# A change to a kernel

A Trainium2 kernel in raw Bass. Each change is traced through the code before it is run; then its result is given, and at the end why.

## The inputs

From the reference program:

~~~python
D_MODEL = 1024
BATCH = 1
SEQ = 128
DEPTH = 1
DEC_BATCH = 1
DEC_SEQ = 1024
PAST_LEN = 128
GRID_W = 64
D_MIX = D_MODEL
D_POOL = D_MIX // 2
POOL_WINDOWS = (2, 4, 8, 16)
POOL_GROUP = D_POOL // len(POOL_WINDOWS)
D_SSM = D_MIX - D_POOL
SSM_P = 16
SSM_G = D_SSM // SSM_P
SSM_N = 64
D_FF = 4 * D_MODEL
EPS = 1e-6
kernel_name = "hybrid_pool_s5_dit_prefix_step"
F32 = jnp.float32
_drawn_inputs = setup_inputs
def setup_inputs(seed: int = 0) -> dict:
    key = jax.random.key(seed)
    ks = iter(jax.random.split(key, 40))
    def nrm(shape, scale):
        return jax.random.normal(next(ks), shape, F32) * scale
    n_idx = jnp.arange(SSM_N, dtype=F32)
    return {
        "x_prompt": nrm((BATCH, SEQ, D_MODEL), 1.0),
        "x_sample": nrm((DEC_BATCH, DEC_SEQ, D_MODEL), 1.0),
        "state_ssm": nrm((DEC_BATCH, DEPTH, 2, SSM_G, SSM_N, 2), 0.3),
        "c": nrm((DEC_BATCH, D_MODEL), 1.0),
        "c_ctx": nrm((D_MODEL,), 1.0),
        "norm_mix": 1.0 + nrm((DEPTH, D_MODEL), 0.02),
        "norm_mlp": 1.0 + nrm((DEPTH, D_MODEL), 0.02),
        "w_ada": nrm((DEPTH, D_MODEL, 6 * D_MODEL), 0.5 * D_MODEL ** -0.5),
        "b_ada": nrm((DEPTH, 6 * D_MODEL), 0.02),
        "w_in": nrm((DEPTH, D_MODEL, D_MIX), D_MODEL ** -0.5),
        "w_out": nrm((DEPTH, D_MIX, D_MODEL), D_MIX ** -0.5),
        "pool_w": nrm((DEPTH, len(POOL_WINDOWS), POOL_GROUP, POOL_GROUP), POOL_GROUP ** -0.5),
        "pool_scale": 1.0 + nrm((DEPTH, D_POOL), 0.1),
        "ssm_a_re": -0.5 + nrm((DEPTH, 2, SSM_G, SSM_N), 0.01),
        "ssm_a_im": math.pi * n_idx + nrm((DEPTH, 2, SSM_G, SSM_N), 0.01),
        "ssm_log_dt": jax.random.uniform(next(ks), (DEPTH, 2, SSM_G), F32,
                                         math.log(1e-3), math.log(1e-1)),
        "ssm_b_re": nrm((DEPTH, 2, SSM_G, SSM_N, SSM_P), (0.5 / SSM_P) ** 0.5),
        "ssm_b_im": nrm((DEPTH, 2, SSM_G, SSM_N, SSM_P), (0.5 / SSM_P) ** 0.5),
        "ssm_c_re": nrm((DEPTH, 2, SSM_G, SSM_P, SSM_N), (0.5 / SSM_N) ** 0.5),
        "ssm_c_im": nrm((DEPTH, 2, SSM_G, SSM_P, SSM_N), (0.5 / SSM_N) ** 0.5),
        "ssm_d": nrm((DEPTH, SSM_G, SSM_P), 1.0),
        "ssm_w_glu": nrm((DEPTH, D_SSM, D_SSM), D_SSM ** -0.5),
        "w_mlp1": nrm((DEPTH, D_MODEL, D_FF), D_MODEL ** -0.5),
        "w_mlp2": nrm((DEPTH, D_FF, D_MODEL), D_FF ** -0.5),
        "norm_out": 1.0 + nrm((D_MODEL,), 0.02),
    }
def setup_inputs(seed=0):
    import zlib
    import numpy as np
    out = dict(_drawn_inputs(seed))
    spreads = {}
    factors = {'state_ssm': 4.738,
     'norm_mix': 3.119,
     'norm_mlp': 6.582,
     'pool_scale': 2.874,
     'ssm_a_re': 4.353,
     'ssm_c_re': 5.579,
     'ssm_c_im': 5.411,
     'norm_out': 2.856}
    for name, (base, spread) in spreads.items():
        noise = np.random.default_rng([zlib.crc32(name.encode()), seed]).standard_normal(out[name].shape)
        drawn = base * np.exp(spread * noise) if base else spread * noise
        out[name] = __import__('jax').numpy.asarray(drawn.astype(out[name].dtype))
    for name, factor in factors.items():
        out[name] = (out[name] * factor).astype(out[name].dtype)
    return out
~~~

## The kernel

This version passes the check below. Parts that the changes do not touch are left out, as marked.

~~~python
import concourse.bass as bass
from concourse import mybir
F32 = mybir.dt.float32
F32R = mybir.dt.float32r
ALU = mybir.AluOpType
ACT = mybir.ActivationFunctionType
P = 128
D = 1024
KB = D // P
LAT, CTX = 1024, 128
T = LAT + CTX
TT = T // P
TG = 384
NG = T // TG
L = 8
CL, CC = LAT // L, CTX // L
CH = CL + CC
G, N, SP = 32, 64, 16
Q = 2 * G
DFF = 4 * D
FC = 256
NFC = DFF // FC
ROWS, GW = 16, 64
EPS = 1e-6
MAGIC = 1.5 * 2.0 ** 23
TWO_PI = (6.28125, 1.93500518798828125e-3, 3.0199159819e-7)
PITCH = GW + 8
PADDED = 31 * PITCH + 8
CPAD = CTX + 16
KBYTE = 1024
RESERVED = 16 * KBYTE + 128
def build(nc, x_prompt, x_sample, state_ssm, c, c_ctx, norm_mix, norm_mlp, w_ada, b_ada, w_in, w_out, pool_w,
          pool_scale, ssm_a_re, ssm_a_im, ssm_log_dt, ssm_b_re, ssm_b_im, ssm_c_re, ssm_c_im, ssm_d,
          ssm_w_glu, w_mlp1, w_mlp2, norm_out, inv_count, y_prompt, y_sample, new_state):
    V, S, PE, GP = nc.vector, nc.scalar, nc.tensor, nc.gpsimd
    def at(name, shape, offset, dt=F32):
        return nc.alloc_sbuf_tensor_at(name, list(shape), dt, offset=offset)
    R_X, R_W, R_RAW, R_A, R_U, R_P, R_S, R_C = (RESERVED + k * 512 for k in (0, 144, 208, 240, 304, 340, 376, 395))
    XH = at("x_hi", [P, KB, T], R_X, F32R)
    XL = at("x_lo", [P, KB, T], R_X + 36 * KBYTE, F32R)
    WH = [at(f"w_hi{i}", [P, 1024], R_W + i * 8 * KBYTE, F32R) for i in range(4)]
    WL = [at(f"w_lo{i}", [P, 1024], R_W + i * 8 * KBYTE + 4 * KBYTE, F32R) for i in range(4)]
    RAW = [at(f"raw{i}", [P, 1024], R_RAW + i * 4 * KBYTE) for i in range(4)]
    XS = [at(f"x_tile{i}", [P, D], R_W + (16 + 4 * i) * KBYTE if i < 2 else R_A + 4 * (i - 1) * KBYTE) for i in range(TT)]
    B2 = at("b_bar_turned", [P, Q, SP], R_W + 24 * KBYTE)
    WB = at("to_state", [P, Q, P], R_A)
    SQ0 = at("square_dump0", [P, D], R_A)
    HT0 = [at(f"h_tile{i}", [P, KB, P], R_S + i * 4 * KBYTE) for i in range(2)]
    PROJ = [at(f"proj{i}", [P, T], R_U + 9 * KBYTE + i * 4608) for i in range(2)]
    POOL = at("pool_in", [P, 4, T], R_P)
    U = at("u_chunks", [P, G, CH], R_U)
    BX = at("b_re_im", [P, Q, SP], R_P)
    BY = at("b_im_re", [P, Q, SP], R_P + 4 * KBYTE)
    ROW0 = at("ada_row0", [2, 512], R_P + 8 * KBYTE)
    BIAS0 = at("ada_bias0", [1, 2048], R_P + 10 * KBYTE)
    small = [R_U]
    def tiny(name, shape):
        n = 4
        for x in shape[1:]:
            n *= x
        small[0] += (n + 31) // 32 * 32
        return at(name, shape, small[0] - (n + 31) // 32 * 32)
    VEC = tiny("vector_rows", [36, P])
    LDT = tiny("log_dt", [Q, 1])
    DT = tiny("dt", [Q, 1])
    AR, AI, EX, TH, KT, RT = (tiny(n, [Q, N]) for n in ("a_re", "a_im", "growth", "angle", "turns", "rest"))
    SR, SH, C0, NR, DEN, RD = (tiny(n, [Q, N]) for n in ("sine", "half_sine", "cosine", "nom", "den", "rden"))
    M1, M2, M3, M4 = (tiny(f"m{i}", [Q, N]) for i in range(4))
    TAB = tiny("tables", [Q, 4, P])
    ZR, ZS, ZT, ZU = (tiny(n, [P, Q]) for n in ("z_re", "z_im_signed", "z_re_signed", "z_im_neg"))
    ZI = tiny("z_im", [P, Q])
    SGN = tiny("sign", [P, 1])
    TB = tiny("b_tmp", [P, Q, SP])
    TW = [tiny(f"to_state_tmp{i}", [P, G, SP]) for i in range(2)]
    PT = [tiny(f"pow_tmp{i}", [P, 4, Q]) for i in range(2)]
    assert small[0] <= R_P
    B1 = at("b_bar", [P, Q, SP], R_C)
    PR = at("pow_re", [P, L + 1, Q], R_C + 4096)
    PI = at("pow_im", [P, L + 1, Q], R_C + 6400)
    ID = at("identity", [P, P], R_C + 8704)
    AQ = at("a8_im_signed", [P, Q], R_C + 9216)
    FIN = at("ctx_final", [P, Q], R_C + 9472)
    ADA = [at(f"ada_cols{i}", [P, 2, KB], R_C + 9728 + 64 * i) for i in range(4)]
    COL = at("vector_cols", [P, 36], R_C + 9984)
    EPSB = at("eps", [P, 1], R_C + 10144)
    CSG = at("c_sign", [P, 1], R_C + 10176)
    ONE = at("ones", [1, 2], R_C + 10208)
    STAT = [at(f"stat{i}", [P, TT], R_C + 10240 + 64 * i) for i in range(3)]
    H = at("states", [P, 2, G, CH], R_X)
    CA = at("from_state", [P, Q, P], R_X + 36 * KBYTE)
    ROW2 = at("ada_row2", [2, 512], R_X + 68 * KBYTE)
    BIAS2 = [at(f"ada_bias2_{i}", [1, 512], o) for i, o in enumerate((R_X + 70 * KBYTE, R_A, R_A + 30 * KBYTE))]
    C1 = at("c_signed", [P, Q, SP], R_W)
    C2 = at("c_turned", [P, Q, SP], R_W + 4 * KBYTE)
    PAD = [at(f"padded{i}", [P, PADDED + CPAD], o) for i, o in enumerate((R_W + 16 * KBYTE, R_S))]
    TP, TQ = (at(f"pair_{n}", [P, 2, 8, CH // 2], R_S + k * 4608) for k, n in enumerate("pq"))
    LOC = at("local", [P, G, P], R_W + 8 * KBYTE)
    o = R_W + 8 * KBYTE + 2 * 9536
    PS_, QS_, RS_ = (at(f"step_{n}", [P, 2, Q], o + 512 * k) for k, n in enumerate("pqr"))
    A2R, A2I = (at(f"a16_{n}", [P, Q], o + 4608 + 256 * k) for k, n in enumerate(("re", "im_signed")))
    DD = at("d_diag", [SP, G, SP], o + 1536)
    ST = at("state_rows", [Q, N, 2], o + 1536 + 2048)
    STR = at("state_rows_split", [Q, 2, N], o + 1536 + 2560)
    KK = at("kernels", [SP, G, 15, SP], R_A)
    CT = at("ca_tmp", [P, G, SP], R_A + 30 * KBYTE)
    CS = at("c_rows", [P, 8, 3, N], R_X + 36 * KBYTE)
    PWS = at("pool_w_sb", [P, 4, P], R_W + 24 * KBYTE)
    INV = at("inv_count_b", [P, T], R_W + 16 * KBYTE + 9536)
    Y = at("y_chunks", [P, G, CH], R_U)
    ACC = at("acc", [P, TT, D], R_A)
    o3 = R_A + 36 * KBYTE
    YR = at("y_rows", [P, 4, T], o3)
    YH = at("y_hi", [P, 4, TG], o3 + 18 * KBYTE, F32R)
    YL = at("y_lo", [P, 4, TG], o3 + 24 * KBYTE, F32R)
    STO = at("state_out", [Q, N, 2], R_S + 9216)
    SZ = [at(f"sigmoid{i}", [P, TG], o3 + 30 * KBYTE + 1536 * i) for i in range(2)]
    SO = at("ssm_out", [P, TG], o3 + 33 * KBYTE)
    GB = at("gate_b", [P, 2, D], R_C)
    FH = at("f_hi", [P, 2, T], o3, F32R)
    FL = at("f_lo", [P, 2, T], o3 + 9 * KBYTE, F32R)
    RL = [at(f"relu{i}", [P, TG], o3 + 18 * KBYTE + 1536 * i) for i in range(2)]
    FT = [at(f"f_tmp{i}", [P, TG], o3 + 21 * KBYTE + 1536 * i) for i in range(2)]
    BT = [at(f"gated{i}", [P, 512], o3 + 24 * KBYTE + 2048 * i) for i in range(4)]
    HT1 = [at(f"h1_tile{i}", [P, KB, P], o3 + 24 * KBYTE + i * 4 * KBYTE) for i in range(2)]
    XN = [at(f"xn_tile{i}", [P, D], o3 + i * 4 * KBYTE) for i in range(2)]
    NO = at("norm_out_b", [P, D], o3 + 32 * KBYTE)
    SQ = at("square_dump", [P, D], o3 + 36 * KBYTE)
    SQ1 = at("square_dump1", [P, D], o3 + 8 * KBYTE)
    BT3 = [at(f"gated3_{i}", [P, 512], R_S + 3072 + 2048 * i) for i in range(3)]
    BANK = [nc.alloc_psum_tensor(f"bank{i}", [P, 512], F32) for i in range(8)]
    def scratch(name, shape):
        return nc.dram_tensor(name, shape, F32, kind="Internal").ap()
    UD, YD = scratch("u_rows", (512, T)), scratch("ssm_rows", (512, T))
    GD = scratch("gates", (2, 2, D))
    names = ["raw0", "raw1", "raw2", "raw3", "ada_used", "w_hi", "w_split", "mm_act", "mm_dve", "ev_act",
             "ev_dve", "vec_in", "dtab_in", "b_in", "bias0_in", "xt0", "xt1", "xt2", "xt3", "xt4", "xt5", "xt6", "xt7", "xt8", "id_ready", "id_zero", "sgn_ready",
             "dve", "pe_small", "col_ready", "silu_done", "ada_mm", "row_ready", "ada_cols",
             "tab_dt", "tab_e", "tab_th", "tab_sin", "wbt", "wbt_mm", "wb_ready", "sq", "root", "xn", "tr", "aff_d", "aff_a",
             "h_hi", "h_lo", "ud_w0", "ud_w1", "ud_w2", "ud_w3", "u_in0", "u_in1", "st_in",
             "cs_in", "inv_in", "dd_in", "dd_ready", "c_mm", "c_ready", "h0_mm", "h_init", "pad_zero", "pooled",
             "ca", "ca_ready", "sc_p", "sc_r", "sc_h", "cx_h", "gates_w", "bias_even_in", "bias_odd_in", "pw_in",
             "kk_mm", "kk_ready", "loc_in", "yd_w", "yr0", "yr1", "yr2",
             "y_split_hi", "y_split", "so", "mix_hi", "mix_pool", "mix_ready", "gb_in",
             "acc_in", "acc_ctx_in", "acc", "filled", "f_ready", "fin_mm", "fin_ready", "fin_out", "no_in", "y_final",
             "out_w", "acts", "tabs", "ada0", "sqr"]
    sem = {n: nc.alloc_semaphore(n) for n in names}
    s = type("Sems", (), sem)
    x_in = [s.xt0, s.xt1, s.xt2, s.xt3, s.xt4, s.xt5, s.xt6, s.xt7, s.xt8]
    N_ADA0, N_IN, N_ADA2, N_GLU, N_OUT = 16, 8, 32, 2, 8
    FIRST_IN = N_ADA0
    FIRST_ADA2 = FIRST_IN + N_IN
    FIRST_GLU = FIRST_ADA2 + N_ADA2
    FIRST_OUT = FIRST_GLU + N_GLU
    FIRST_MLP = FIRST_OUT + N_OUT
    raw_in = [s.raw0, s.raw1, s.raw2, s.raw3]
    PARTS = [1, 0, 2, 3, 4, 5]
    def raw_landed(eng, n):
        eng.wait_ge(raw_in[n % 4], 16 * (n // 4 + 1))
    def w_slot(w):
        if w < N_IN:
            return w % 2
        return (0, 3, 1, 2)[(w - N_IN) % 4]
# ... lines 163 to 170 left out
    A_STRAIGHT = 96
    B_STRAIGHT = 72
    def y_split(g):
        if g == NG - 1:
            return YH[:], YL[:]
        cols = slice((g + 1) * TG, (g + 2) * TG)
        return XH[:, 4:KB, cols], XL[:, 4:KB, cols]
    def bias_row(k):
        return BIAS2[0 if k % 2 == 0 else 1 if k < 7 else 2]
    def turn_banks(t, odd):
        return (BANK[4], BANK[5]) if t % 2 == 0 else (BANK[odd], BANK[odd + 1])
    LAG = 3
    def grid(buf, r0, r1, shift=0):
        o = (r0 + 8) * PITCH + 8
        return buf[:, o:o + (r1 - r0) * PITCH].rearrange("p (r c) -> p r c", c=PITCH)[:, :, shift:shift + GW]
    def ctx(buf, lo, hi):
        return buf[:, PADDED + 8 + lo:PADDED + 8 + hi]
# ... lines 188 to 219 left out
    def lat_j3(ap):
        return ap.rearrange("p (j c) -> p j c", c=CL)
    uds = [s.ud_w0, s.ud_w1, s.ud_w2, s.ud_w3]
    @block.sync
    def _(sp):
        def free(n):
            m = n - 4
            if m < 0:
                return
            if m < FIRST_IN:
                sp.wait_ge(s.ada_used, m + 1)
            elif m < FIRST_ADA2:
                sp.wait_ge(s.w_split, m - FIRST_IN + 1)
            elif m < FIRST_GLU:
                sp.wait_ge(s.ada_used, N_ADA0 + m - FIRST_ADA2 + 1)
            else:
                sp.wait_ge(s.w_split, N_IN + m - FIRST_GLU + 1)
        def load(n, dst, src):
            free(n)
            sp.dma_start(dst, src).then_inc(raw_in[n % 4], 16)
        def load_ada(n, i):
            part, k = PARTS[i // KB], i % KB
            load(n, RAW[n % 4][:], ada_v[:, k, part * D:(part + 1) * D])
        for i, (v, n) in enumerate(((c[0], 8), (c_ctx, 8), (norm_mix[0], 8), (norm_mlp[0], 8), (pool_scale[0], 4))):
            sp.dma_start(VEC[8 * i:8 * i + n, :], v.rearrange("(k p) -> k p", p=P)).then_inc(s.vec_in, 16)
        for i in range(N_ADA0):
            load_ada(i, i)
        for i in range(N_IN):
            n = FIRST_IN + i
            load(n, RAW[n % 4][:].rearrange("p (k f) -> p k f", k=KB), in_v[:, :, i * P:(i + 1) * P])
        sp.wait_ge(s.wbt, 2 * L)
        sp.dma_start(ST[:].rearrange("q n r -> q (n r)"), state_ssm[0, 0].rearrange("d g n r -> (d g) (n r)")).then_inc(s.st_in, 16)
        for i in range(4):
            load_ada(FIRST_ADA2 + i, N_ADA0 + i)
        for half in range(2):
            sp.wait_ge(uds[2 * half], 16)
# ... lines 256 to 317 left out
    def _(gp):
# ... lines 319 to 326 left out
        gp.wait_ge(s.sgn_ready, 2)
        GP.memset(ONE[:], 1.0).then_inc(s.sgn_ready, 1)
        for t in range(TT):
            if t:
# ... lines 331 to 336 left out
        def window_setup(gi):
            if gi:
                gp.wait_ge(s.pooled, gi)
            for i in range(2):
                GP.memset(PAD[i][:], 0.0).then_inc(s.pad_zero, 1)
                gp.wait_ge(s.pad_zero, 2 * gi + i + 1)
            gp.dma_start(INV[:], inv_count[gi].partition_broadcast(P)).then_inc(s.inv_in, 16)
# ... lines 344 to 371 left out
        for j in range(L):
            gp.dma_start(LOC[j * SP:(j + 1) * SP, :, :], kv[:, :, (L - 1 - j) * SP:(L - 1 - j) * SP + P]).then_inc(s.loc_in, 16)
        gp.wait_ge(s.gates_w, 16 * 2 * 2)
        gp.wait_ge(s.cx_h, 1)
        gp.dma_start(GB[:].rearrange("p a d -> p (a d)"), GD[0].rearrange("a d -> (a d)").partition_broadcast(P)).then_inc(s.gb_in, 16)
        gp.wait_ge(s.acc_in, 16)
        for i in range(B_STRAIGHT):
# ... lines 379 to 386 left out
        gp.wait_ge(s.ev_dve, B_STRAIGHT)
        gp.dma_start(GB[:].rearrange("p a d -> p (a d)"), GD[1].rearrange("a d -> (a d)").partition_broadcast(P)).then_inc(s.gb_in, 16)
        gp.wait_ge(s.tr, 2 * TT)
        gp.dma_start(NO[:], norm_out.partition_broadcast(P)).then_inc(s.no_in, 16)
# ... lines 391 to 397 left out
    def _(act):
# ... lines 399 to 401 left out
        for k in range(2):
            part = PARTS[k]
            act.dma_start(BIAS0[:, k * D:(k + 1) * D], b_ada[:, part * D:(part + 1) * D]).then_inc(s.bias0_in, 16)
        for dst, top, bot in ((BX, ssm_b_re, ssm_b_im), (BY, ssm_b_im, ssm_b_re)):
            act.dma_start(dst[0:N], top[0].rearrange("d g n p -> n (d g) p")).then_inc(s.b_in, 16)
# ... lines 407 to 416 left out
        def stats(t, src, dump, base):
            S.activation(dump, src, ACT.Square, accum_out=STAT[0][:, t:t + 1]).then_inc(s.sq, 1)
            act.wait_ge(s.sq, base + t + 1)
            S.activation(STAT[1][:, t:t + 1], STAT[0][:, t:t + 1], ACT.Sqrt, bias=EPSB[:], scale=1.0 / D).then_inc(s.root, 1)
        def affine(t, ht, ada, base):
            cond = 0 if t < L else 1
            act.wait_ge(s.tr, base + t + 1)
            if base + t >= 2:
                act.wait_ge(s.h_lo, base + t - 1)
            for k in range(4, KB):
                S.activation(ht[t % 2][:, k, :], turn_banks(t, 6 if base else 2)[1][:, (k - 4) * P:(k - 3) * P], ACT.Identity,
                             scale=ADA[ada][:, cond, k:k + 1], bias=ADA[ada + 1][:, cond, k:k + 1]).then_inc(s.aff_a, 1)
        def round_hi(t, ht, base):
            act.wait_ge(s.aff_a, 4 * (base + t + 1))
            act.wait_ge(s.aff_d, 4 * (base + t + 1))
            S.activation(XH[:, :, t * P:(t + 1) * P], ht[t % 2][:], ACT.Copy).then_inc(s.h_hi, 1)
        def split_hi(w, n):
            raw_landed(act, n)
            if w < N_IN:
                if w >= 2:
                    act.wait_ge(s.mm_act, 3 * (w - 1))
            elif w == N_IN:
                act.wait_ge(s.mm_act, 68)
            elif w == N_IN + 1:
                act.wait_ge(s.cx_h, 1)
            elif w < N_IN + 4:
                act.wait_ge(s.mm_act, 84)
            elif w in (N_IN + 6, N_IN + 7):
                act.wait_ge(s.mm_act, A_STRAIGHT)
            else:
                act.wait_ge(s.mm_dve, 18 * max((w - N_IN - 4) // 2, 1))
            S.activation(WH[w_slot(w)][:], RAW[n % 4][:], ACT.Copy).then_inc(s.w_hi, 1)
        act.wait_ge(s.tabs, 2)
        for t in range(TT):
            act.wait_ge(x_in[t], 16 if t < L else 16 * L)
            stats(t, XS[t][:], SQ0[:], 0)
        n_row = 0
        for part in range(2):
            for hf in range(2):
                act.wait_ge(s.ada_mm, part + 1)
                if n_row:
                    act.wait_ge(s.ada_cols, n_row)
                S.activation(ROW0[:], BANK[2 * part + hf][0:2, :], ACT.Copy).then_inc(s.row_ready, 1)
                n_row += 1
        act.wait_ge(s.ada0, 2)
        affine(0, HT0, 0, 0)
        for t in range(TT):
            if t + 1 < TT:
                affine(t + 1, HT0, 0, 0)
            round_hi(t, HT0, 0)
            if t < 2:
                split_hi(t, FIRST_IN + t)
        uds = [s.ud_w0, s.ud_w1, s.ud_w2, s.ud_w3]
        a = 0
        for mb in range(KB):
            for g in range(NG):
                act.wait_ge(s.mm_act, a + 1)
                src = BANK[a % 4][:, 0:TG]
                if mb < 4:
                    if a == 0:
                        act.wait_ge(s.tabs, 4)
                    dst = POOL[:, mb, :]
                    dl = dst[:, 0:LAT].rearrange("p (c j) -> p j c", j=L)
                    if g < 2:
                        S.activation(dl[:, 3 * g:3 * g + 3, :], src.rearrange("p (j c) -> p j c", c=CL), ACT.Copy).then_inc(s.ev_act, 1)
                    else:
                        S.activation(dl[:, 6:8, :], src[:, 0:256].rearrange("p (j c) -> p j c", c=CL), ACT.Copy).then_inc(s.acts, 1)
                        S.activation(dst[:, LAT:T].rearrange("p (c j) -> p j c", j=L),
                                     src[:, 256:384].rearrange("p (j c) -> p j c", c=CC), ACT.Copy).then_inc(s.ev_act, 1)
                else:
                    if mb >= 6:
                        act.wait_ge(uds[mb - 6], 16)
                    if a == 12:
                        act.wait_ge(s.wbt, 2 * L)
                    S.activation(PROJ[mb % 2][:, g * TG:(g + 1) * TG], src, ACT.Copy).then_inc(s.ev_act, 1)
                a += 1
            if mb >= 4:
                act.wait_ge(s.ev_act, a)
                act.dma_start(UD[(mb - 4) * P:(mb - 3) * P, :], PROJ[mb % 2][:]).then_inc(uds[mb - 4], 16)
            if mb == 4:
                for b in range(16):
                    act.wait_ge(s.wbt_mm, b + 1)
                    S.activation(WB[:, 4 * b:4 * b + 4, :].rearrange("p q c -> p (q c)"), BANK[6 + b % 2][:], ACT.Copy)\
                     .then_inc(s.wb_ready, 1)
            if mb + 2 < KB:
                split_hi(mb + 2, FIRST_IN + mb + 2)
        act.wait_ge(s.mm_act, 24)
        for b in range(32):
# ... lines 505 to 509 left out
            if d == 0:
                S.activation(hs[:, :, 1:CL], src[:, :, 0:CL - 1], ACT.Copy).then_inc(s.acts, 1)
                S.activation(hs[:, :, CL + 1:CH], src[:, :, CL:CH - 1], ACT.Copy).then_inc(s.acts, 1)
                S.activation(fin, src[:, :, CH - 1:CH], ACT.Copy).then_inc(s.ev_act, 1)
            else:
                S.activation(hs[:, :, CL - 1:0:-1], src[:, :, 1:CL], ACT.Copy).then_inc(s.acts, 1)
                S.activation(hs[:, :, CH - 1:CL:-1], src[:, :, CL + 1:CH], ACT.Copy).then_inc(s.acts, 1)
                S.activation(fin, src[:, :, CL:CL + 1], ACT.Copy).then_inc(s.ev_act, 1)
            a += 1
        for b in range(8):
            act.wait_ge(s.c_mm, b + 1)
            src = BANK[6 + b % 2]
            S.activation(C1[:, 8 * b:8 * b + 8, :].rearrange("p q c -> p (q c)"), src[:, 0:P], ACT.Copy, scale=CSG[:])\
             .then_inc(s.c_ready, 1)
            S.activation(C2[:, 8 * b:8 * b + 8, :].rearrange("p q c -> p (q c)"), src[:, P:2 * P], ACT.Copy, scale=-1.0)\
             .then_inc(s.c_ready, 1)
        def load_bias(k):
            if k == 7:
                act.wait_ge(s.ca_ready, 2 * L)
            act.dma_start(bias_row(k)[:], b_ada[:, 2 * D + 512 * k:2 * D + 512 * (k + 1)])\
               .then_inc(s.bias_odd_in if k % 2 else s.bias_even_in, 16)
        for k in range(2):
            load_bias(k)
        def ada_row(k):
            part, hf = k // 2, k % 2
            act.wait_ge(s.ada_mm, 3 + k)
            if k + 2 < 8:
                load_bias(k + 2)
            if k in (1, 2, 7):
                act.wait_ge(s.gates_w, {1: 16, 2: 32, 7: 48}[k])
            S.activation(ROW2[:], BANK[4 + k % 2][0:2, :], ACT.Copy).then_inc(s.row_ready, 1)
            if part in (0, 3):
                act.wait_ge(s.row_ready, 5 + k)
                act.dma_start(GD[part // 3, :, hf * 512:hf * 512 + 512], ROW2[:]).then_inc(s.gates_w, 16)
            else:
                act.wait_ge(s.ada_cols, 3 + k)
                cols = BANK[7][:, 64 + 8 * (k % 4):72 + 8 * (k % 4)].rearrange("p (k a) -> p a k", a=2)
                dst = ADA[3 if part == 1 else 2][:, :, 4 * hf:4 * hf + 4]
                S.activation(dst, cols, ACT.Copy).then_inc(s.acts, 1)
        for k in range(6):
            ada_row(k)
        for b in range(16):
            act.wait_ge(s.kk_mm, b + 1)
            S.activation(KK[:, 2 * b:2 * b + 2].rearrange("p g e c -> p (g e c)"), BANK[6 + b % 2][0:SP, 0:480], ACT.Copy)\
             .then_inc(s.kk_ready, 1)
        for k in range(6, 8):
            ada_row(k)
        for gi in range(4):
            act.wait_ge(s.mm_act, a + NG)
            for g in range(NG):
                S.activation(POOL[:, gi, g * TG:(g + 1) * TG], BANK[a % 4][:, 0:TG], ACT.Copy, scale=COL[:, 32 + gi:33 + gi])\
                 .then_inc(s.ev_act, 1)
                a += 1
        for w in range(2):
            split_hi(N_IN + w, FIRST_GLU + w)
        for b in range(16):
            act.wait_ge(s.mm_act, a + 1)
# ... lines 567 to 570 left out
        for g in range(NG):
            S.activation(XH[:, 0:4, g * TG:(g + 1) * TG], POOL[:, :, g * TG:(g + 1) * TG], ACT.Copy).then_inc(s.mix_hi, 1)
        for w in range(2, 4):
            split_hi(N_IN + w, FIRST_GLU + w)
        for g, q in enumerate((s.yr0, s.yr1, s.yr2)):
            act.wait_ge(q, 16)
            S.activation(y_split(g)[0], YR[:, :, g * TG:(g + 1) * TG], ACT.Copy).then_inc(s.y_split_hi, 1)
        for w in range(4, 6):
            split_hi(N_IN + w, FIRST_GLU + w)
        for g in range(NG):
            for m in range(4):
# ... lines 582 to 586 left out
        assert a == A_STRAIGHT
        for w in range(6, N_GLU + N_OUT + 2):
            split_hi(N_IN + w, FIRST_GLU + w)
        W1 = N_IN + N_GLU + N_OUT
        for t in range(1, TT + LAG + 1):
            u = t - 1
# ... lines 593 to 599 left out
        def w_hi_loop(ch, i, ahead):
            w, n = W1 + i + 4 * ahead, FIRST_MLP + i + 4 * ahead
            act.wait_ge(raw_in[n % 4], ch * 16 + 16 * (n // 4 + 1))
            if i >= 2:
                act.wait_ge(s.mm_dve, ch * 18 + B_STRAIGHT)
            else:
                act.wait_ge(s.mm_act, ch * 6 + (A_STRAIGHT + 6))
            S.activation(WH[w_slot(w)][:], RAW[n % 4][:], ACT.Copy).then_inc(s.w_hi, 1)
        def act_chunk(ch, last=False):
            for i in range(6):
                if i in (2, 3):
                    w_hi_loop(ch, i, 0)
                act.wait_ge(s.mm_act, ch * 6 + (A_STRAIGHT + i + 1))
                if i >= 2:
                    act.wait_ge(s.f_ready, ch * 6 + (i - 1))
                S.activation(RL[i % 2][:], BANK[i % 4][:, 0:TG], ACT.Relu).then_inc(s.ev_act, 1)
            if not last:
                for i in range(2):
                    w_hi_loop(ch, i, 1)
        with act.Fori(0, NFC - 1) as ch:
            act_chunk(ch)
        act_chunk(NFC - 1, last=True)
        for t in range(TT):
            act.wait_ge(s.acc, B_STRAIGHT + 18 * (NFC - 1) + 2 * (t + 1))
# ... lines 624 to 627 left out
    def _(dve):
        count = [0]
        def then(ins):
            count[0] += 1
            ins.then_inc(s.dve, 1)
            dve.wait_ge(s.dve, count[0])
# ... lines 634 to 671 left out
        def to_state(d, j0):
            q0 = d * G
            for j in range(j0, j0 + 4):
                e = L - 1 - j if d == 0 else j
                out = WB[:, q0:q0 + G, j * SP:(j + 1) * SP]
                pr = PR[:, e, q0:q0 + G].unsqueeze(2).to_broadcast([P, G, SP])
                pi = PI[:, e, q0:q0 + G].unsqueeze(2).to_broadcast([P, G, SP])
                tt(out, B1[:, q0:q0 + G, :], pr, ALU.mult).then_inc(s.dve, 1)
                tt(TW[j % 2][:], B2[:, q0:q0 + G, :], pi, ALU.mult).then_inc(s.dve, 1)
                count[0] += 2
                dve.wait_ge(s.dve, count[0])
                tt(out, out, TW[j % 2][:], ALU.add).then_inc(s.wbt, 1)
                dve.wait_ge(s.wbt, d * L + j + 1)
        def normed(t, src, dst, base):
            dve.wait_ge(s.root, base + t + 1)
            then(V.reciprocal(STAT[2][:, t:t + 1], STAT[1][:, t:t + 1]))
            ts(dst, src, STAT[2][:, t:t + 1], None, ALU.mult).then_inc(s.xn, 1)
        def affine(t, ht, ada, base):
            cond = 0 if t < L else 1
            dve.wait_ge(s.tr, base + t + 1)
            if base + t >= 2:
                dve.wait_ge(s.h_lo, base + t - 1)
            for k in range(4):
                ts(ht[t % 2][:, k, :], turn_banks(t, 6 if base else 2)[0][:, k * P:(k + 1) * P], ADA[ada][:, cond, k:k + 1],
                   ADA[ada + 1][:, cond, k:k + 1], ALU.mult, ALU.add).then_inc(s.aff_d, 1)
        def round_lo(t, ht, base):
            dve.wait_ge(s.h_hi, base + t + 1)
            tt(XL[:, :, t * P:(t + 1) * P], ht[t % 2][:], XH[:, :, t * P:(t + 1) * P].bitcast(F32), ALU.subtract).then_inc(s.h_lo, 1)
        def split_lo(w, n):
            dve.wait_ge(s.w_hi, w + 1)
            tt(WL[w_slot(w)][:], RAW[n % 4][:], WH[w_slot(w)][:].bitcast(F32), ALU.subtract).then_inc(s.w_split, 1)
        def ada_scale(dst, cols, norm, hf):
            for cond in range(2):
                then(stt(dst[:, cond, 4 * hf:4 * hf + 4], cols[:, cond, :], 1.0,
                         COL[:, norm + 4 * hf:norm + 4 * hf + 4], ALU.add, ALU.mult))
        dve.wait_ge(s.pe_small, 2)
        tb = BANK[6][:, 0:4 * Q].rearrange("p (i q) -> p i q", i=4)
# ... lines 709 to 727 left out
        def zq(z):
            return z[:].unsqueeze(2).to_broadcast([P, Q, SP])
# ... lines 730 to 739 left out
        for k in range(4):
            cols = BANK[7][:, 64 + 8 * k:72 + 8 * k].rearrange("p (k a) -> p a k", a=2)
            if k < 2:
                ada_scale(ADA[0], cols, 16, k)
            else:
                V.tensor_copy(ADA[1][:, :, 4 * (k - 2):4 * (k - 2) + 4], cols).then_inc(s.ada0, 1)
        dve.wait_ge(s.ada0, 2)
        affine(0, HT0, 0, 0)
        for t in range(TT):
            if t + 1 < TT:
                affine(t + 1, HT0, 0, 0)
            round_lo(t, HT0, 0)
            if t < 2:
                split_lo(t, FIRST_IN + t)
        for w in range(2, N_IN):
            if w < 6:
                to_state((w - 2) // 2, w % 2 * 4)
            split_lo(w, FIRST_IN + w)
            if w == 5:
                pool_window(dve, tt, then, V.tensor_copy, 0)
                pool_window(dve, tt, then, V.tensor_copy, 1)
            elif w == 6:
                dve.wait_ge(s.st_in, 16)
                V.tensor_copy(STR[:], ST[:].rearrange("q n r -> q r n")).then_inc(s.h0_mm, 1)
                pool_window(dve, tt, then, V.tensor_copy, 2)
        pool_window(dve, tt, then, V.tensor_copy, 3)
# ... lines 766 to 800 left out
        def at_slot(v, i):
            return v[:, :, :, bass.ds(i, 1)] if not isinstance(i, int) else v[:, :, :, i:i + 1]
# ... lines 803 to 839 left out
        for w in range(2):
            split_lo(N_IN + w, FIRST_GLU + w)
        dve.wait_ge(s.fin_mm, 1)
        V.tensor_copy(STO[:], BANK[6][0:Q, 0:P].rearrange("q (r n) -> q n r", r=2)).then_inc(s.fin_ready, 1)
# ... lines 844 to 847 left out
        for w in range(2, 4):
            split_lo(N_IN + w, FIRST_GLU + w)
        def gate_out(i):
            o_ = i % 18
            if o_ in (2, 8) and i >= 18:
                w = 4 + 2 * (i // 18) + (0 if o_ == 2 else 1)
                split_lo(N_IN + w, FIRST_GLU + w)
            cond = 0 if o_ // 2 < L else 1
            dve.wait_ge(s.mm_dve, i + 1)
            if i >= 3:
                dve.wait_ge(s.acc, i - 2)
            tt(BT3[i % 3][:], BANK[i % 4][:], GB[:, cond, (o_ % 2) * 512:(o_ % 2) * 512 + 512], ALU.mult).then_inc(s.ev_dve, 1)
# ... lines 860 to 898 left out
        def lo_loop(ch, i, ahead):
            w, n = W1 + i + 4 * ahead, FIRST_MLP + i + 4 * ahead
            dve.wait_ge(s.w_hi, ch * 4 + (w + 1))
            tt(WL[w_slot(w)][:], RAW[n % 4][:], WH[w_slot(w)][:].bitcast(F32), ALU.subtract).then_inc(s.w_split, 1)
        def square(ch, i):
            g, m = i // 2, i % 2
            cols = slice(g * TG, (g + 1) * TG)
            dve.wait_ge(s.ev_act, ch * 6 + (A_STRAIGHT + i + 1))
            dve.wait_ge(s.mm_dve, ch * 18 + (B_STRAIGHT - 18 + 6 * (g + 1)))
            if i >= 2:
                dve.wait_ge(s.f_ready, ch * 6 + (i - 1))
            tt(FT[i % 2][:], RL[i % 2][:], RL[i % 2][:], ALU.mult).then_inc(s.sqr, 1)
            dve.wait_ge(s.sqr, ch * 12 + (2 * i + 1))
            V.tensor_copy(FH[:, m, cols], FT[i % 2][:]).then_inc(s.sqr, 1)
            dve.wait_ge(s.sqr, ch * 12 + (2 * i + 2))
            tt(FL[:, m, cols], FT[i % 2][:], FH[:, m, cols].bitcast(F32), ALU.subtract).then_inc(s.f_ready, 1)
        def gate(ch, i):
            cond = 0 if i // 2 < L else 1
            dve.wait_ge(s.mm_dve, ch * 18 + (B_STRAIGHT + i + 1))
            dve.wait_ge(s.acc, ch * 18 + (B_STRAIGHT + max(i - 3, 0)))
            tt(BT[i % 4][:], BANK[(6 + i) % 4][:], GB[:, cond, (i % 2) * 512:(i % 2) * 512 + 512], ALU.mult).then_inc(s.ev_dve, 1)
        dve.wait_ge(s.gb_in, 32)
        def chunk(ch, last=False):
            for i in range(6):
                square(ch, i)
                if i in (3, 4):
                    lo_loop(ch, i - 1, 0)
            for i in range(18):
                gate(ch, i)
                if not last and i in (2, 6):
                    lo_loop(ch, 0 if i == 2 else 1, 1)
                if last and i >= 5 and i % 2 == 1:
                    final(i // 2 - 2)
        def final(t):
            dve.wait_ge(s.root, 2 * TT + t + 1)
            then(V.reciprocal(STAT[2][:, t:t + 1], STAT[1][:, t:t + 1]))
            stt(ACC[:, t, :], ACC[:, t, :], STAT[2][:, t:t + 1], NO[:], ALU.mult, ALU.mult).then_inc(s.y_final, 1)
        with dve.Fori(0, NFC - 1) as ch:
            chunk(ch)
        dve.wait_ge(s.no_in, 16)
        chunk(NFC - 1, last=True)
        final(TT - 2)
        final(TT - 1)
    @block.tensor
    def _(pe):
        mm = PE.matmul
        def three(out, stat, mov, first, last):
            (sh_, sl), (mh, ml) = stat, mov
            mm(out, sh_, mh, start=first, stop=False)
            mm(out, sh_, ml, start=False, stop=False)
            return mm(out, sl, mh, start=False, stop=last)
        pe.wait_ge(s.vec_in, 80)
        pe.wait_ge(s.id_ready, 1)
        PE.transpose(BANK[7][:, 0:36], VEC[:], ID[0:36, 0:36]).then_inc(s.pe_small, 1)
        def ada_unit(n, banks, k):
            raw_landed(pe, n)
            cv = COL[:, 0:16].rearrange("p (a k) -> p a k", a=2)[:, :, k]
            for hf in range(2):
                last = mm(BANK[banks[hf]][0:2, :], cv, RAW[n % 4][:, hf * 512:hf * 512 + 512], start=(k == 0), stop=False)
            last.then_inc(s.ada_used, 1)
        pe.wait_ge(s.silu_done, 1)
        pe.wait_ge(s.bias0_in, 32)
        pe.wait_ge(s.sgn_ready, 3)
        for part in range(2):
            for k in range(KB):
                ada_unit(part * KB + k, (2 * part, 2 * part + 1), k)
            for hf in range(2):
                last = mm(BANK[2 * part + hf][0:2, :], ONE[:], BIAS0[:, part * D + hf * 512:part * D + hf * 512 + 512],
                          start=False, stop=True)
            last.then_inc(s.ada_mm, 1)
            if part == 0:
                pe.wait_ge(s.tabs, 3)
                for i in range(4):
                    last = PE.transpose(BANK[6][:, i * Q:(i + 1) * Q], TAB[:, i, :], ID[0:Q, 0:Q])
                last.then_inc(s.pe_small, 1)
        for k in range(4):
            pe.wait_ge(s.row_ready, k + 1)
            for i in range(4):
                last = PE.transpose(BANK[7][:, 64 + 8 * k + 2 * i:66 + 8 * k + 2 * i], ROW0[:, i * P:(i + 1) * P], ID[0:2, 0:2])
            last.then_inc(s.ada_cols, 1)
        def turn_tile(t, src, base):
            pe.wait_ge(s.xn, base + t + 1)
            if t >= 2:
                pe.wait_ge(s.aff_d, 4 * (base + t - 1))
                pe.wait_ge(s.aff_a, 4 * (base + t - 1))
            for k in range(KB):
                last = PE.transpose(turn_banks(t, 6 if base else 2)[k // 4][:, (k % 4) * P:(k % 4 + 1) * P], src[:, k * P:(k + 1) * P], ID[:])
            last.then_inc(s.tr, 1)
        for t in range(TT):
            turn_tile(t, XS[t], 0)
        a = 0
        def bank_free(a):
            if a >= 4:
                pe.wait_ge(s.ev_act, a - 3)
            else:
                pe.wait_ge(s.row_ready, a + 1)
        for mb in range(KB):
            pe.wait_ge(s.w_split, mb + 1)
            wh = WH[mb % 2][:].rearrange("p (k f) -> p k f", k=KB)
            wl = WL[mb % 2][:].rearrange("p (k f) -> p k f", k=KB)
            for g in range(NG):
                if mb == 0:
                    pe.wait_ge(s.h_lo, 3 * (g + 1))
                bank_free(a)
                for k in range(KB):
                    last = three(BANK[a % 4][:, 0:TG], (wh[:, k], wl[:, k]),
                                 (XH[:, k, g * TG:(g + 1) * TG], XL[:, k, g * TG:(g + 1) * TG]), k == 0, k == KB - 1)
                last.then_inc(s.mm_act, 1)
                a += 1
# ... lines 1008 to 1015 left out
        for b in range(32):
# ... lines 1017 to 1023 left out
            for i in range(2):
                last = mm(BANK[a % 4][:, i * CH:(i + 1) * CH], WB[:, d * G + g0 + i, :], U[:, g0 + i, :], start=True, stop=True)
            last.then_inc(s.mm_act, 1)
            a += 1
            if b == 3:
                pe.wait_ge(s.h0_mm, 1)
                PE.transpose(BANK[6][:, 0:Q], STR[:].rearrange("q r n -> q (r n)"), ID[0:Q, 0:Q]).then_inc(s.pe_small, 1)
        for b in range(8):
            if b == 0:
                pe.wait_ge(s.cs_in, 48)
                pe.wait_ge(s.h_init, 2)
            if b >= 2:
                pe.wait_ge(s.c_ready, 2 * (b - 1))
            PE.transpose(BANK[6 + b % 2][:, 0:P], CS[:, b, 0:2, :].rearrange("p k n -> p (k n)"), ID[:])
            PE.transpose(BANK[6 + b % 2][:, P:2 * P], CS[:, b, 1:3, :].rearrange("p k n -> p (k n)"), ID[:]).then_inc(s.c_mm, 1)
        def ada_part(part):
            for k in range(KB):
                n = FIRST_ADA2 + part * KB + k
                raw_landed(pe, n)
                if k == 0:
                    if part:
                        pe.wait_ge(s.row_ready, 4 + 2 * part)
                    else:
                        pe.wait_ge(s.aff_a, 4 * TT)
                        pe.wait_ge(s.aff_d, 4 * TT)
                cv = COL[:, 0:16].rearrange("p (a k) -> p a k", a=2)[:, :, k]
                for hf in range(2):
                    last = mm(BANK[4 + hf][0:2, :], cv, RAW[n % 4][:, hf * 512:hf * 512 + 512], start=(k == 0), stop=False)
                last.then_inc(s.ada_used, 1)
            for hf in range(2):
                pe.wait_ge(s.bias_odd_in if hf else s.bias_even_in, 16 * (part + 1))
                mm(BANK[4 + hf][0:2, :], ONE[:], bias_row(2 * part + hf)[:], start=False, stop=True).then_inc(s.ada_mm, 1)
                if part in (1, 2):
                    k_ = 2 * part + hf
                    pe.wait_ge(s.row_ready, 5 + k_)
                    if k_ == 2:
                        pe.wait_ge(s.c_ready, 16)
                    else:
                        pe.wait_ge(s.acts, 68 + k_ - 2)
                    for i in range(4):
                        o = 64 + 8 * (k_ % 4) + 2 * i
                        last = PE.transpose(BANK[7][:, o:o + 2], ROW2[:, i * P:(i + 1) * P], ID[0:2, 0:2])
                    last.then_inc(s.ada_cols, 1)
        for part in range(3):
            ada_part(part)
        pe.wait_ge(s.ca_ready, 16)
        pe.wait_ge(s.dd_ready, 1)
        for b in range(16):
            if b >= 2:
                pe.wait_ge(s.kk_ready, b - 1)
            else:
                pe.wait_ge(s.acts, 72)
            for i in range(2):
                g = 2 * b + i
                o = BANK[6 + b % 2][0:SP, i * 240:(i + 1) * 240]
                mm(o[:, 0:112], B1[:, G + g, :], CA[:, G + g, SP:P], start=(i == 0), stop=False, skip_group_check=True)
                mm(o[:, 112:128], B1[:, G + g, :], C1[:, G + g, :], start=False, stop=False, skip_group_check=True)
                mm(o[:, 112:128], B1[:, g, :], C1[:, g, :], start=False, stop=False, skip_group_check=True)
                mm(o[:, 112:128], ID[0:SP, 0:SP], DD[:, g, :], start=False, stop=True, skip_group_check=True)
                last = mm(o[:, 128:240], B1[:, g, :], CA[:, g, 0:112], start=False, stop=True, skip_group_check=True)
            last.then_inc(s.kk_mm, 1)
        ada_part(3)
        def channel_map(i, a):
# ... lines 1087 to 1091 left out
            if g < 2:
                last = mm(lat_j3(out[:, 0:TG]), PWS[:, gi, :], lat[:, 3 * g:3 * g + 3, :], start=True, stop=True)
            else:
                mm(lat_j3(out[:, 0:256]), PWS[:, gi, :], lat[:, 6:8, :], start=True, stop=True)
                last = mm(out[:, 256:384].rearrange("p (j c) -> p j c", c=CC), PWS[:, gi, :],
                          src[:, LAT:T].rearrange("p (c j) -> p j c", j=L), start=True, stop=True)
            last.then_inc(s.mm_act, 1)
        pe.wait_ge(s.pw_in, 16)
# ... lines 1100 to 1103 left out
        for b in range(16):
            pe.wait_ge(s.filled, b // 4 + 1)
            bank_free(a)
            for i in range(2):
                g = 2 * b + i
                o = BANK[a % 4][:, i * CH:(i + 1) * CH]
                mm(o, LOC[:, g, :], U[:, g, :], start=True, stop=False, skip_group_check=True)
                mm(o, CA[:, g, :], H[:, 0, g, :], start=False, stop=False, skip_group_check=True)
                mm(o[:, 0:CL], CA[:, G + g, :], H[:, 1, g, CL - 1::-1], start=False, stop=True, skip_group_check=True)
                last = mm(o[:, CL:CH], CA[:, G + g, :], H[:, 1, g, CH - 1:CL - 1:-1], start=False, stop=True,
                          skip_group_check=True)
            last.then_inc(s.mm_act, 1)
            a += 1
        pe.wait_ge(s.cx_h, 1)
        PE.transpose(BANK[6][0:Q, 0:P], FIN[:], ID[:]).then_inc(s.fin_mm, 1)
        def out_pair(b, t):
            for n in range(2):
# ... lines 1121 to 1125 left out
                if o_ < 4:
                    pe.wait_ge(s.ev_act, 81 + o_)
                elif 18 <= o_ < 22:
                    pe.wait_ge(s.ev_act, A_STRAIGHT - 3 + o_ % 4)
                else:
                    pe.wait_ge(s.ev_dve, o_ - 3)
                for r in range(2):
                    k, w = 2 * b + r, w_slot(N_IN + (N_GLU + 2 * b if b else 0) + r)
                    last = three(BANK[o_ % 4][:], (XH[:, k, t * P:(t + 1) * P], XL[:, k, t * P:(t + 1) * P]),
                                 (WH[w][:, n * 512:n * 512 + 512], WL[w][:, n * 512:n * 512 + 512]), r == 0, r == 1)
# ... lines 1136 to 1154 left out
        for b in range(1, 3):
            pe.wait_ge(s.w_split, N_IN + N_GLU + 2 * b + 2)
            for t in range(TT):
                out_pair(b, t)
        W1 = N_IN + N_GLU + N_OUT
        def hidden(ch, outs):
            for i in outs:
# ... lines 1162 to 1166 left out
                pe.wait_ge(s.h_lo, TT + 3 * (g + 1))
                for k in range(KB):
                    w = w_slot(W1 + k // 4)
                    wh = WH[w][:].rearrange("p (k f) -> p k f", k=4)[:, k % 4, m * P:(m + 1) * P]
# ... lines 1171 to 1174 left out
        def back(ch):
            pe.wait_ge(s.w_split, ch * 4 + (W1 + 4))
            for i in range(18):
# ... lines 1178 to 1187 left out
                last.then_inc(s.mm_dve, 1)
        pe.wait_ge(s.w_split, N_IN + N_GLU + N_OUT)
        for t in range(TT):
            out_pair(3, t)
# ... lines 1192 to 1204 left out
_INS = ["x_prompt", "x_sample", "state_ssm", "c", "c_ctx", "norm_mix", "norm_mlp", "w_ada", "b_ada", "w_in", "w_out",
        "pool_w", "pool_scale", "ssm_a_re", "ssm_a_im", "ssm_log_dt", "ssm_b_re", "ssm_b_im", "ssm_c_re", "ssm_c_im",
        "ssm_d", "ssm_w_glu", "w_mlp1", "w_mlp2", "norm_out"]
_OUTS = [(1, CTX, D), (1, LAT, D), (1, 1, 2, G, N, 2)]
def _inverse_counts():
    import numpy as np
    def span(n, w):
        t = np.arange(n)
        return np.clip(t + w // 2, 0, n) - np.clip(t - w // 2, 0, n)
    out = np.empty((4, T), np.float32)
    for i in range(4):
        w = 2 << i
        out[i, :LAT] = (1.0 / np.outer(span(ROWS, w), span(GW, w))).ravel()
        out[i, LAT:] = 1.0 / span(CTX, w)
    return out
def kernel(**inputs):
    import numpy as np
    import concourse.bacc as bacc
    from concourse.bass_utils import run_bass_kernel_spmd
    nc = bacc.Bacc("TRN2", target_bir_lowering=False, num_devices=1)
    arrays = {f"in_{n}": np.ascontiguousarray(inputs[n]) for n in _INS}
    arrays["in_inv_count"] = _inverse_counts()
    args = [nc.dram_tensor(n, a.shape, mybir.dt.from_np(a.dtype), kind="ExternalInput").ap() for n, a in arrays.items()]
    outs = [nc.dram_tensor(f"out_{i}", shape, F32, kind="ExternalOutput").ap() for i, shape in enumerate(_OUTS)]
    build(nc, *args, *outs)
    r = run_bass_kernel_spmd(nc, [arrays], core_ids=[0])
    return tuple(r.results[0][f"out_{i}"] for i in range(len(_OUTS)))
~~~

## The check

Each version is built for the chip and then run in the instruction-level simulator with its race detector on. The run must end, and the outputs must be finite and agree with the reference within bounds. A version can fail by a data race, a semaphore race, a deadlock, NaN or inf, wrong values, a read of memory that it has not written, or a refusal by the build. The simulator fills memory that was never written with NaN and refuses most reads of bytes that still belong to an earlier tile.

## Change 1, to the kernel above

~~~diff
--- before.py
+++ after.py
@@ -52,6 +52,7 @@
     BX = at("b_re_im", [P, Q, SP], R_P)
     BY = at("b_im_re", [P, Q, SP], R_P + 4 * KBYTE)
     ROW0 = at("ada_row0", [2, 512], R_P + 8 * KBYTE)
+    ROW1 = [at(f"ada_row1_{i}", [2, 512], R_P + (14 + 2 * i) * KBYTE) for i in range(2)]
     BIAS0 = at("ada_bias0", [1, 2048], R_P + 10 * KBYTE)
     small = [R_U]
     def tiny(name, shape):
@@ -146,7 +147,7 @@
     sem = {n: nc.alloc_semaphore(n) for n in names}
     s = type("Sems", (), sem)
     x_in = [s.xt0, s.xt1, s.xt2, s.xt3, s.xt4, s.xt5, s.xt6, s.xt7, s.xt8]
-    N_ADA0, N_IN, N_ADA2, N_GLU, N_OUT = 16, 8, 32, 2, 8
+    N_ADA0, N_IN, N_ADA2, N_GLU, N_OUT = 24, 8, 24, 2, 8
     FIRST_IN = N_ADA0
     FIRST_ADA2 = FIRST_IN + N_IN
     FIRST_GLU = FIRST_ADA2 + N_ADA2
@@ -458,14 +459,20 @@
                     act.wait_ge(s.ada_cols, n_row)
                 S.activation(ROW0[:], BANK[2 * part + hf][0:2, :], ACT.Copy).then_inc(s.row_ready, 1)
                 n_row += 1
+        act.dma_start(BIAS0[:, 0:D], b_ada[:, 2 * D:3 * D]).then_inc(s.bias0_in, 16)
         act.wait_ge(s.ada0, 2)
         affine(0, HT0, 0, 0)
         for t in range(TT):
             if t + 1 < TT:
                 affine(t + 1, HT0, 0, 0)
             round_hi(t, HT0, 0)
-            if t < 2:
-                split_hi(t, FIRST_IN + t)
+            if 6 <= t < 8:
+                split_hi(t - 6, FIRST_IN + t - 6)
+        for hf in range(2):
+            act.wait_ge(s.ada_mm, 3 + hf)
+            S.activation(ROW1[hf][:], BANK[hf][0:2, :], ACT.Copy).then_inc(s.row_ready, 1)
+            act.wait_ge(s.row_ready, 5 + hf)
+            act.dma_start(GD[0, :, hf * 512:hf * 512 + 512], ROW1[hf][:]).then_inc(s.gates_w, 16)
         uds = [s.ud_w0, s.ud_w1, s.ud_w2, s.ud_w3]
         a = 0
         for mb in range(KB):
@@ -528,25 +535,25 @@
                 act.wait_ge(s.ca_ready, 2 * L)
             act.dma_start(bias_row(k)[:], b_ada[:, 2 * D + 512 * k:2 * D + 512 * (k + 1)])\
                .then_inc(s.bias_odd_in if k % 2 else s.bias_even_in, 16)
-        for k in range(2):
+        for k in range(2, 4):
             load_bias(k)
         def ada_row(k):
             part, hf = k // 2, k % 2
             act.wait_ge(s.ada_mm, 3 + k)
             if k + 2 < 8:
                 load_bias(k + 2)
-            if k in (1, 2, 7):
-                act.wait_ge(s.gates_w, {1: 16, 2: 32, 7: 48}[k])
+            if k == 7:
+                act.wait_ge(s.gates_w, 48)
             S.activation(ROW2[:], BANK[4 + k % 2][0:2, :], ACT.Copy).then_inc(s.row_ready, 1)
-            if part in (0, 3):
+            if part == 3:
                 act.wait_ge(s.row_ready, 5 + k)
-                act.dma_start(GD[part // 3, :, hf * 512:hf * 512 + 512], ROW2[:]).then_inc(s.gates_w, 16)
+                act.dma_start(GD[1, :, hf * 512:hf * 512 + 512], ROW2[:]).then_inc(s.gates_w, 16)
             else:
                 act.wait_ge(s.ada_cols, 3 + k)
                 cols = BANK[7][:, 64 + 8 * (k % 4):72 + 8 * (k % 4)].rearrange("p (k a) -> p a k", a=2)
                 dst = ADA[3 if part == 1 else 2][:, :, 4 * hf:4 * hf + 4]
                 S.activation(dst, cols, ACT.Copy).then_inc(s.acts, 1)
-        for k in range(6):
+        for k in range(2, 6):
             ada_row(k)
         for b in range(16):
             act.wait_ge(s.kk_mm, b + 1)
@@ -749,8 +756,8 @@
             if t + 1 < TT:
                 affine(t + 1, HT0, 0, 0)
             round_lo(t, HT0, 0)
-            if t < 2:
-                split_lo(t, FIRST_IN + t)
+            if 6 <= t < 8:
+                split_lo(t - 6, FIRST_IN + t - 6)
         for w in range(2, N_IN):
             if w < 6:
                 to_state((w - 2) // 2, w % 2 * 4)
@@ -986,10 +993,19 @@
             last.then_inc(s.tr, 1)
         for t in range(TT):
             turn_tile(t, XS[t], 0)
+            if t < KB:
+                if t == 0:
+                    pe.wait_ge(s.row_ready, 2)
+                ada_unit(2 * KB + t, (0, 1), t)
+        pe.wait_ge(s.bias0_in, 48)
+        for hf in range(2):
+            mm(BANK[hf][0:2, :], ONE[:], BIAS0[:, hf * 512:hf * 512 + 512], start=False, stop=True).then_inc(s.ada_mm, 1)
         a = 0
         def bank_free(a):
             if a >= 4:
                 pe.wait_ge(s.ev_act, a - 3)
+            elif a < 2:
+                pe.wait_ge(s.row_ready, 5 + a)
             else:
                 pe.wait_ge(s.row_ready, a + 1)
         for mb in range(KB):
@@ -1038,10 +1054,10 @@
             PE.transpose(BANK[6 + b % 2][:, P:2 * P], CS[:, b, 1:3, :].rearrange("p k n -> p (k n)"), ID[:]).then_inc(s.c_mm, 1)
         def ada_part(part):
             for k in range(KB):
-                n = FIRST_ADA2 + part * KB + k
+                n = FIRST_ADA2 + (part - 1) * KB + k
                 raw_landed(pe, n)
                 if k == 0:
-                    if part:
+                    if part > 1:
                         pe.wait_ge(s.row_ready, 4 + 2 * part)
                     else:
                         pe.wait_ge(s.aff_a, 4 * TT)
@@ -1051,7 +1067,7 @@
                     last = mm(BANK[4 + hf][0:2, :], cv, RAW[n % 4][:, hf * 512:hf * 512 + 512], start=(k == 0), stop=False)
                 last.then_inc(s.ada_used, 1)
             for hf in range(2):
-                pe.wait_ge(s.bias_odd_in if hf else s.bias_even_in, 16 * (part + 1))
+                pe.wait_ge(s.bias_odd_in if hf else s.bias_even_in, 16 * part)
                 mm(BANK[4 + hf][0:2, :], ONE[:], bias_row(2 * part + hf)[:], start=False, stop=True).then_inc(s.ada_mm, 1)
                 if part in (1, 2):
                     k_ = 2 * part + hf
@@ -1064,7 +1080,7 @@
                         o = 64 + 8 * (k_ % 4) + 2 * i
                         last = PE.transpose(BANK[7][:, o:o + 2], ROW2[:, i * P:(i + 1) * P], ID[0:2, 0:2])
                     last.then_inc(s.ada_cols, 1)
-        for part in range(3):
+        for part in range(1, 3):
             ada_part(part)
         pe.wait_ge(s.ca_ready, 16)
         pe.wait_ge(s.dd_ready, 1)
~~~

### Trace

1. The diff, in order.
   - `ROW1`: two new `[2, 512]` rows at `R_P + 14` and `R_P + 16` KiB.
   - `N_ADA0` 16→24 and `N_ADA2` 32→24, which move the RAW load numbers.
   - ACT: a third `BIAS0` load; `split_hi` for w = 0, 1 moves to t = 6, 7; two `ROW1` copies out of BANK[0..1], each followed by a DMA to `GD[0]` on `gates_w`.
   - ACT: `load_bias` and `ada_row` start at k = 2, and the `gates_w` waits for k = 1, 2 go.
   - DVE: `split_lo` moves likewise.
   - PE: `ada_unit(2 * KB + t, (0, 1), t)` goes between tile transposes, with a bias matmul per half; `bank_free` changes for a < 2; `ada_part` is renumbered to start at 1.

2. Load numbering. `FIRST_IN` = 24, `FIRST_ADA2` = 32, `FIRST_GLU` = 56; the last was 16+8+32 = 56 before. The slot n % 4 stays the same for FIRST_IN. `free(24)` waits `ada_used` 21, `free(31)` has m = 27 and waits `w_split` 4, and `free(32)` waits `w_split` 5. `ada_part(1)` starts at n = 32 and part 3 ends at 55, so the printed numbering is consistent. The rest of the sync loads are left out.

3. Does the interleave on PE deadlock? Unit 16 needs RAW n = 16, freed at `ada_used` 13, which precedes it. Unit 23 needs `ada_used` 20, met by unit 19 at t = 3. ACT at t = 6 needs raw 24, freed by unit 20 at t = 4. PE reaches that after `turn_tile(4)`, which needs `aff_a` and `aff_d` at 12, done well before ACT's t = 6. Raw 25 needs unit 21, also early enough. At the old position t = 0 this would have been a cycle; `if 6 <= t < 8` avoids it. DVE follows `w_hi` at the same t. No cycle.

4. PSUM. Tile transposes use BANK[4..5] for even t and BANK[2..3] for odd t, while the new matmuls use BANK[0..1]. The old contents of 0 and 1 are copied at `row_ready` 1 and 2, and PE has `pe.wait_ge(s.row_ready, 2)`. The accumulation groups sit one per bank with `start=(k == 0)`, so no `first_mm` clears the other. ACT reads BANK[hf] after `ada_mm` 3+hf, attached to that bank's bias matmul. The projection's a = 0, 1 then wait `row_ready` 5 and 6, the two `ROW1` copies. For a = 2, 3 the old waits remain, with `h_lo` 9 at a = 2 covering the transposes. This closes.

5. Bias row. `BIAS0[:, 0:D]` is overwritten after ACT has waited `ada_mm` 2, attached to a matmul issued after the part 0 bias read; the Trainium skill's TensorE page says matmuls complete in program order. PE reads the new row after `bias0_in` 48. The earlier wait for 32 cannot be met by the third load, since that load follows `ada_mm` 2. Closed.

6. Do `ROW1` and `BIAS0` collide? `BIAS0` covers R_P + 10 to 18 KiB. `ROW1[0]` is 14 to 16 and `ROW1[1]` 16 to 18, over the upper half of `BIAS0`. That half is last read by part 1, before `ada_mm` 2; ROW1 is written after `ada_mm` 3. The new bias DMA stays in 10 to 14 KiB. Closed.

7. Counters. `row_ready`: four from ROW0, 5 and 6 from ROW1, then 7 to 12 for k = 2..7, so `5 + k` still holds. `ada_mm` `3 + k` holds: 3 and 4 early, 5 for k = 2. `ada_cols` holds. Bias loads: k = 2 gives even 16, matching `16 * part` with part = 1; k = 6 gives 48 for part 3. `gates_w`: two early DMAs plus k = 6 make 48 before k = 7, so that wait requires all three; GP's wait for 64 requires all four.

8. Are the removed `gates_w` waits missed for ROW2? Its first writer is now k = 2, and no DMA reads ROW2 before k = 6. k = 3 to 6 follow `ada_cols` waits for the transposes that read ROW2. Those removals are sound for ROW2. They leave the two early DMAs out of `ROW1` with no wait until the `gates_w` 48 at k = 7 and GP's 64.

9. Who else writes `ROW1`'s bytes? `POOL = at("pool_in", [P, 4, T], R_P)` has rows of T × 4 = 4608 bytes. `POOL[:, 3, :]` spans R_P + 13824 to 18432. `ROW1[0]` spans 14336 to 16384 and `ROW1[1]` 16384 to 18432, so both lie inside it, on partitions 0 and 1. `POOL[:, 0..2]` ends at 13824 and touches neither.

10. ACT issues the DMAs `act.dma_start(GD[0, ...], ROW1[hf][:])`, then enters the mb loop. At mb = 3, a = 9, it writes `dl[:, 0:3, :]`, elements c × 8 + j over the whole latent row, hence bytes 13824 up to nearly 17920, through both ROW1 rows; the context part at g = 2 reaches 18432. Is the DMA's read finished? The waits on ACT between are `mm_act` 1..10, `tabs` 4 at a = 0, and inside `split_hi` for w = 2..4 raw landings and `mm_act`. None is `gates_w`. The row_ready wait before each DMA orders the copy before the DMA, not the DMA before a later write.

11. Could another engine carry the order? The printed PE projection waits are `w_split`, `h_lo`, `row_ready` and `ev_act`; DVE's splits wait `w_hi`; sync waits `ada_used` and `w_split`. Lines are left out on GP, sync and PE, but before the change every `gates_w` increment came from `ada_row`, which ACT reaches only after the whole mb loop. Any hidden wait for a positive `gates_w` value upstream of a = 9 would have deadlocked the passing version. The diff adds no such wait, so none exists.

12. Does the issuing queue order it? The Trainium skill's DMA page says the completion semaphore is the ordering available to a kernel author, and a DMA's data moves on SDMA engines after issue. ACT's program order therefore does not hold the POOL write behind the read of ROW1. Much matmul time separates them, so the values would probably come out right, yet nothing orders the pair.

13. Remaining places. GB still loads after `gates_w` 64. `part > 1` leaves part 1 with the `aff_a` and `aff_d` waits that part 0 had for BANK[4..5], and part 2 waits `row_ready` 8, given by k = 3. These close.

14. Ranking: one fault stands, certain on every schedule as an unordered pair: the gate DMAs' read of `ROW1` against ACT's write of `POOL[:, 3, :]`. The likely report is a data race in SBUF at about R_P + 14 KiB, partitions 0 and 1, before any output is compared.

Verdict before the run: it fails with a data race (chance of passing: 5 in 100).

### Result

The version failed with a data race.

~~~text
RaceCondition: Single-core race (core 0)
WRITE(pool_in_79) without proper synchronization with prior op READ(ada_row1_0_84) that updates gates_w to 16, but this WRITE only waited on gates_w >= 0. The prior op is SDMA packets on HWDGE queue of Activation (qActDynamicHW) engines 0,1 (#10 on engine 0).
Prior Instruction I-1130 : ACT DMACopy wait:S[row_ready]>=5 out=[dt.float32@gates_set:[[1024, 2], [1, 512]]] in=[dt.float32@ada_row1_0_84_set:[[512, 2], [1, 512]]] queue=qActDynamicHW mode=Copy oob_is_err=True cce_op=AluOpType.bypass single_packet=False ant_dge_precooked=True  update:S[gates_w]+=16
Current Instruction I-1167 : ACT Activation wait:S[mm_act]>=10 out=[dt.float32@pool_in_79_set+3456:[[4608, 128], [1, 3], [8, 128]]] in=[dt.float32@bank1_set:[[512, 128], [1, 384]], 0, 1, 0] func=ActivationFunctionType.Copy  update:S[ev_act]++1
~~~

## Trying a fix

Step 10 found it. In the message `READ(ada_row1_0_84)` is the first `GD[0]` DMA, which takes `gates_w` to 16; `WRITE(pool_in_79)` at +3456 elements is the a = 9 copy into `POOL[:, 3, :]`, holding only `mm_act` 10. ACT must wait for both DMAs, so `gates_w` 32, there.

~~~diff
--- before.py
+++ after.py
@@ -483,4 +483,6 @@
                     if a == 0:
                         act.wait_ge(s.tabs, 4)
+                    if a == 9:
+                        act.wait_ge(s.gates_w, 32)
                     dst = POOL[:, mb, :]
                     dl = dst[:, 0:LAT].rearrange("p (c j) -> p j c", j=L)
~~~

At a = 9 exactly two DMAs have been issued on `gates_w`, each adding 16, so 32 means both `ROW1` reads are over. ACT issued them earlier and they wait for nothing later, so no cycle appears. The later DMAs come after this wait, and the totals 48 and 64 stay. No new bytes or semaphores are used. What remains is a second fault in the left-out loads or waits that depend on the shifted `ada_used` numbers; that risk is modest. Chance of passing: 86 in 100.

The patched version passed the check.

The run confirms that the wait for `gates_w` 32 clears the report, with no deadlock and outputs within bounds; the patched version was not run on a chip. The patch cures the fault without surplus order, since the a = 9 copy is the first to reach either `ROW1` row. It gives up only the freedom of that copy, and of ACT's work behind it, to run beside those DMAs. The modest risk seen in the left-out loads did not show.

## Why change 1 failed

The deciding rule, in line with the Trainium skill's DMA page: the program order of the engine that issued a DMA does not show that the DMA is over, even for later work of that engine; here the wait for its full completion count was missing. Before the change the gate rows left from `ROW2` at `R_X + 68` KiB, outside `POOL`, and were issued after the mb loop. A chip has no other order here either. The long run of matmuls between makes corruption improbable; not run.

The trace in hindsight. The forecast was right. Steps 9 and 10 decided it, and both hold: the byte overlap, then the missing `gates_w` wait before a = 9. Step 11 reached past left-out lines by deduction from the passing version, and the pass of the patched version agrees: one wait before a = 9 was all that lacked. That pass also settles the deadlock question of step 3 and the counters of step 7 for the simulator. No second fault was named, and none showed.

To carry over. When a new staging buffer that a DMA reads is placed in a region reused later, compute which later tensor covers its bytes, and require every compute engine's write there to be ordered after the DMA's read has finished, for example by a wait for its full completion count, even on the engine that issued it.
